# A change to a kernel

A Trainium2 kernel in raw Bass. Each change is traced through the code before it is run; then its result is given, and at the end why.

## The inputs

From the reference program:

~~~python
D_MODEL = 1024
BATCH = 1
SEQ = 1024
DEPTH = 1
DEC_BATCH = 1
DEC_SEQ = 512
PAST_LEN = 128
D_MIX = D_MODEL
HEAD_DIM = 64
CONV_W = 3 * D_MIX // 8
FOURIER_W = D_MIX // 4
SGU_W = D_MIX - CONV_W - FOURIER_W
CONV_HEADS = CONV_W // HEAD_DIM
FOURIER_GROUPS = FOURIER_W // HEAD_DIM
SGU_HEADS = SGU_W // HEAD_DIM
CONV_K = 3
CHUNK = 128
IN_W = 3 * CONV_W + FOURIER_W + 2 * SGU_W
SPLITS = (CONV_W, 2 * CONV_W, 3 * CONV_W, 3 * CONV_W + FOURIER_W, 3 * CONV_W + FOURIER_W + SGU_W)
N_EXPERTS = 16
CAPACITY_FACTOR = 2
D_EXPERT = D_MODEL
N_MOD = 6
EPS = 1e-6
kernel_name = 'hybrid_parallel_conv_fourier_sgu_ec_moe_encoder'
_drawn_inputs = setup_inputs
def setup_inputs(seed: int = 0) -> dict:
    key = jax.random.key(seed)
    ks = jax.random.split(key, 24)
    nrm = jax.random.normal
    f32 = jnp.float32
    return {
        'x_prompt': nrm(ks[0], (BATCH, SEQ, D_MODEL), f32),
        'x_sample': nrm(ks[1], (DEC_BATCH, DEC_SEQ, D_MODEL), f32),
        'c_prompt': nrm(ks[2], (BATCH, D_MODEL), f32),
        'c_sample': nrm(ks[3], (DEC_BATCH, D_MODEL), f32),
        'w_ada': nrm(ks[4], (DEPTH, D_MODEL, N_MOD * D_MODEL), f32) * (0.5 * D_MODEL ** -0.5),
        'b_ada': nrm(ks[5], (DEPTH, N_MOD * D_MODEL), f32) * 0.02,
        'g_mix': 1.0 + 0.02 * nrm(ks[6], (DEPTH, D_MODEL), f32),
        'w_in': nrm(ks[7], (DEPTH, D_MODEL, IN_W), f32) * D_MODEL ** -0.5,
        'conv_w': nrm(ks[8], (DEPTH, CONV_K, CONV_W), f32) * CONV_K ** -0.5,
        'g_sgu': 1.0 + 0.02 * nrm(ks[9], (DEPTH, SGU_W), f32),
        'w_spatial': nrm(ks[10], (DEPTH, SGU_HEADS, CHUNK, CHUNK), f32) * CHUNK ** -0.5,
        'b_spatial': 1.0 + 0.02 * nrm(ks[11], (DEPTH, SGU_HEADS, CHUNK), f32),
        'g_grp': 1.0 + 0.02 * nrm(ks[12], (DEPTH, D_MIX), f32),
        'w_out': nrm(ks[13], (DEPTH, D_MIX, D_MODEL), f32) * D_MIX ** -0.5,
        'g_ffn': 1.0 + 0.02 * nrm(ks[14], (DEPTH, D_MODEL), f32),
        'w_router': nrm(ks[15], (DEPTH, D_MODEL, N_EXPERTS), f32) * D_MODEL ** -0.5,
        'w_gate': nrm(ks[16], (DEPTH, N_EXPERTS, D_MODEL, D_EXPERT), f32) * D_MODEL ** -0.5,
        'w_up': nrm(ks[17], (DEPTH, N_EXPERTS, D_MODEL, D_EXPERT), f32) * D_MODEL ** -0.5,
        'w_down': nrm(ks[18], (DEPTH, N_EXPERTS, D_EXPERT, D_MODEL), f32) * D_EXPERT ** -0.5,
        'g_final': 1.0 + 0.02 * nrm(ks[19], (D_MODEL,), f32),
    }
def setup_inputs(seed=0):
    import zlib
    import numpy as np
    out = dict(_drawn_inputs(seed))
    spreads = {}
    factors = {'g_mix': 5.952,
     'g_sgu': 8.0,
     'b_spatial': 8.0,
     'g_grp': 8.0,
     'g_ffn': 8.0,
     'g_final': 2.829}
    for name, (base, spread) in spreads.items():
        noise = np.random.default_rng([zlib.crc32(name.encode()), seed]).standard_normal(out[name].shape)
        drawn = base * np.exp(spread * noise) if base else spread * noise
        out[name] = __import__('jax').numpy.asarray(drawn.astype(out[name].dtype))
    for name, factor in factors.items():
        out[name] = (out[name] * factor).astype(out[name].dtype)
    return out
~~~

## The kernel

This version passes the check below. Parts that the changes do not touch are left out, as marked.

~~~python
import numpy as np
import concourse.bass as bass
from concourse import mybir
P = 128
D = 1024
KB = D // P
W = (1024, 512)
BASE = (0, W[0])
TOK = sum(W)
NT = TOK // P
GT = 4
GW = GT * P
# ... lines 13 to 21 left out
NE = 16
CAP_P, CAP_S = 2 * W[0] // NE, 2 * W[1] // NE
CAP = CAP_P + CAP_S
CAPS = (CAP_P, CAP_S)
# ... lines 26 to 28 left out
CW = 256
N_CH = 12
RAW = 4
SPL = 6
# ... lines 33 to 43 left out
BLOCKS = (range(0, 3), range(3, 5), range(5, 8))
SPLIT_ORDER = [b for k in NORMS for b in BLOCKS[k]]
ROUTER = {2: (("tokens", 5), ("blocks", 6)), 3: (("logits", 6),), 4: (("tokens", 6), ("blocks", 7)), 5: (("logits", 7),),
# ... lines 47 to 51 left out
def z_steps(s):
    order = ["zf0", "zf1", "zv0", "ab0", "zv1", "vt0", "zv2", "vt1", "zu0", "vt2", "zu1", "zu2", "zc0", "sv0", "za0", "zb0",
             "zc1", "za1", "ssq2", "zb1", "zc2", "za2", "zb2"]
    out, blocks, ada = [], 0, 0
    for name in order:
        step = (name[:-1], int(name[-1]))
        out.append(step)
        if step[0] in COL:
            blocks += 1
            for _ in range(2 if s == 0 and blocks >= len(FIRST) else 0):
# ... lines 62 to 81 left out
def bank_events():
# ... lines 83 to 116 left out
    for s in range(2):
        for n, (kind, i) in enumerate(z_steps(s)):
# ... lines 119 to 141 left out
            for what, t in ROUTER.get(n, ()) if s else ():
                if what == "tokens":
                    job("lt", 0, t)
                if what == "blocks":
# ... lines 146 to 172 left out
                    job("ssq", s, 0)
            if t == 0:
                job("ssq", s, 1)
            if t >= 2 and (s, t) != (1, TL[1] - 1):
                job("lg", s, t - 2)
        if s == 0:
            x_blocks(1, 0, 0, 4)
            for kind, i in FIRST:
                opened(kind, 1, i, 0)
            x_blocks(1, 0, 4, KB)
            for kind, i in FIRST:
                filled(kind, 1, i, 0)
    job("lt", 1, 1)
    job("lg", 1, 2)
    job("lt", 1, 2)
    router_blocks(1, 3)
    job("lg", 1, 3)
    job("lt", 1, 3)
    for g in range(NG[1]):
        job("aff", 1, g)
    for k in range(GT):
        opened("xe", k)
    job("idx", 1)
    return events
def drainer_of(key):
    name = key[0]
    if name in ("adam", "mod", "ada"):
        return "dve_mod"
    if name == "ssq":
        return "dve_sums"
    if name == "h2T" and key[1] and key[2] in (TL[1] - 3, TL[1] - 2):
        return "act"
    if name in ("hT", "h2T"):
        return "act" if key[3] % 2 == 0 else "dve"
    if name == "ab":
        return "dve" if key[3] else "act"
    if name == "out":
        return "act" if key[3] == NORMS[0] and key[1:3] != (1, TL[1] - 1) else "dve"
    return "act" if name in ("zc", "zf", "zu", "zv", "vt", "lg", "even") else "dve"
ADA_HALF = {("adam", 0): 0, ("mod", 0): 1, ("adam", 1): 0, ("mod", 1): 1, ("ada", 0): 0, ("ada", 1): 1, ("ada", 2): 0,
            ("ada", 3): 1}
def bank_plan(events):
    home, before, user, now_open, left = {}, {}, {}, set(), {b: -1 for b in range(8)}
    last_ada = max(n for n, (what, key) in enumerate(events) if key in ADA_HALF)
    for n, (what, key) in enumerate(events):
# ... lines 218 to 220 left out
        elif key[0] == "xe":
# ... lines 222 to 234 left out
def dft_constants():
# ... lines 236 to 240 left out
        both = np.stack([np.cos(ang), -np.sin(ang)], 3) / np.sqrt(s * HD)
# ... lines 242 to 247 left out
    return {"dft_0": seq(W[0]), "dft_1": seq(W[1]), "dft_head": head.astype(np.float32),
            "ident": np.eye(P, dtype=np.float32)}
def encoder_kernel(nc, a, y_p, y_s):
    K = 1024
# ... lines 252 to 300 left out
    raw = at("raw", 0, [RAW, KB * CW])
    xe = at("xe", 32 * K, [2, D])
    xT = at("xT", 40 * K, [KB, 2 * CAP], F32R)
    hid = at("hid", 52 * K, [FB, 2 * CAP], F32R)
    whi = at("whi", 64 * K, [SPL, KB * CW], F32R)
    wlo = at("wlo", 112 * K, [SPL, KB * CW], F32R)
    gu_l = at("gu_l", 160 * K, [2, 2, CAP])
    gu = at("gu", 163 * K, [2, 2, CAP])
    sg = at("sg", 166 * K, [2, CAP])
    hidf = at("hidf", 167.5 * K, [2, CAP])
# ... lines 311 to 325 left out
    ident = small("ident_sb", [P])
# ... lines 327 to 357 left out
    ps = nc.alloc_psum_tensor("ps", [P, 8, GW], F32)
# ... lines 359 to 369 left out
    home, before = bank_plan(events)
# ... lines 371 to 383 left out
    def bank(*key):
        return ps[:, home[key], :]
    def ada_bank(*key):
        return bank(*key)[:, AW * ADA_HALF[key]:AW * (ADA_HALF[key] + 1)]
# ... lines 388 to 431 left out
    xe_in, scattered = sems("xe_in", "scattered")
# ... lines 433 to 443 left out
    w_hi, w_split = sems("w_hi", "w_split")
    t_filled, t_hi, t_lo = sems("t_filled", "t_hi", "t_lo")
    gu_filled, lo_copied, gu_summed = sems("gu_filled", "lo_copied", "gu_summed")
    silu_done, hid_done, hid_hi, hid_lo = sems("silu_done", "hid_done", "hid_hi", "hid_lo")
    d_used, ysl_copied, ye_sum, ye_ready, ye_free = sems("d_used", "ysl_copied", "ye_sum", "ye_ready", "ye_free")
    gate_cur, idx_cur, first_rows, prompt_in, prompt_hi, prompt_lo = sems(
        "gate_cur", "idx_cur", "first_rows", "prompt_in", "prompt_hi", "prompt_lo")
    ssf_ready, var_f, std_f, rsf_ready, fin_ready = sems("ssf_ready", "var_f", "std_f", "rsf_ready", "fin_ready")
    accg_in, rows_sum, ssr_ready, var_r, std_r, rows_ready, rows_out, root_set = sems(
        "accg_in", "rows_sum", "ssr_ready", "var_r", "std_r", "rows_ready", "rows_out", "root_set")
    x_of = (a["x_prompt"][0], a["x_sample"][0])
    seq_of = [0] * TL[0] + [1] * TL[1]
    def x_rows(tt):
        s = seq_of[tt]
        return x_of[s][P * (tt - T0[s]):P * (tt - T0[s] + 1), :]
    def out_rows(tt):
        s = seq_of[tt]
        return (y_p, y_s)[s][0, P * (tt - T0[s]):P * (tt - T0[s] + 1), :]
    w_in, w_ada, w_out = a["w_in"][0], a["w_ada"][0], a["w_out"][0]
    w_g = a["w_gate"][0].rearrange("e (k p) f -> e p k f", p=P)
    w_u = a["w_up"][0].rearrange("e (k p) f -> e p k f", p=P)
    w_d = a["w_down"][0].rearrange("e (k p) f -> e p k f", p=P)
    def first_of(k, first, end):
        return ps[:, k, 0:2 * CAP].rearrange("p (a n) -> p a n", a=2)[:, :, first:end]
    def load_chunk(eng, e, j):
        slot = raw[:, j % RAW, :]
        if j < 8:
            src = (w_g, w_u)[j % 2][e, :, :, CW * (j // 2):CW * (j // 2 + 1)]
            dst = slot.rearrange("p (k f) -> p k f", k=KB)
        else:
            src = w_d[e, :, 2 * (j - 8):2 * (j - 8) + 2, :]
            dst = slot.rearrange("p (k f) -> p k f", k=2)
        eng.dma_start(dst, src).then_inc(raw_in[j % RAW], 16)
    with nc.Block() as block:
        @block.sync
        def _(sp):
            for name, at_row, n in (("c_prompt", V_C, 8), ("c_sample", V_C + 8, 8), ("g_mix", V_GMIX, 8),
                                    ("g_grp", V_GGRP, 8), ("g_sgu", V_GSGU, 3)):
                sp.dma_start(rows[at_row:at_row + n, :], a[name].rearrange("a (b n) -> (a b) n", n=P)
                             ).then_inc(rows_in, 16)
            sp.dma_start(rows[V_CONV:V_CONV + 9, :], a["conv_w"].rearrange("a k (b n) -> (a k b) n", n=P)
                         ).then_inc(rows_in, 16)
            def load_stream(n):
                c = stream[n]
# ... lines 488 to 571 left out
            with sp.Fori(0, NE - 1) as e:
                for j in range(N_CH):
                    sp.wait_ge(w_split, e * N_CH + (j + 1))
# ... lines 575 to 579 left out
            for j in range(N_CH - RAW):
                sp.wait_ge(w_split, (NE - 1) * N_CH + j + 1)
# ... lines 582 to 585 left out
            sp.wait_ge(t_filled, NE * 4)
            for tt in range(NT):
                if 2 <= tt < 10 and tt % 2 == 0:
                    sp.wait_ge(w_split, (NE - 1) * N_CH + 8 + tt // 2)
# ... lines 590 to 598 left out
        def _(pool):
# ... lines 600 to 622 left out
            def gather(e, copies):
# ... lines 624 to 627 left out
                pool.indirect_dma_start(xe[:, 0, :], None, h2_d, bass.IndirectOffsetOnAxis(ap=icur[:, 0:1], axis=0)
                                        ).then_inc(xe_in, 16)
                pool.indirect_dma_start(xe[:, 1, 0:D // 2], None, h2_half,
# ... lines 631 to 635 left out
                pool.wait_ge(ye_ready, e * 3 + 3)
                pool.sem_inc(pool_tick, 1)
                pool.indirect_dma_start(acc_d, bass.IndirectOffsetOnAxis(ap=iscat[:, 0:1], axis=0), ye[:, 0, :],
                                        None, compute_op=ALU.add).then_inc(scattered, 16)
                pool.indirect_dma_start(acc_d, bass.IndirectOffsetOnAxis(ap=iscat[0:CAP_S, 1:2], axis=0),
                                        ye[0:CAP_S, 1, :], None, compute_op=ALU.add).then_inc(scattered, 16)
                pool.wait_ge(scattered, e * 32 + 32)
                pool.nop().then_inc(ye_free, 1)
            pool.wait_ge(routed, 3)
            wait_filled(pool, "out", 1, TL[1] - 1, 1, 1)
            for i in range(GT):
                pool.wait_ge(h2_out[i], 16 * TL[0] // GT)
            pool.tensor_copy(icur[:, 0:1], rowg[:, 0, 0:1]).then_inc(idx_cur, 1)
            pool.wait_ge(idx_cur, 1)
            pool.indirect_dma_start(xe[:, 0, :], None, h2_d[0:W[0], :],
                                    bass.IndirectOffsetOnAxis(ap=icur[:, 0:1], axis=0)).then_inc(xe_in, 16)
            for i in range(2):
                pool.wait_ge(x2_out[i], 16 * NT // 2)
# ... lines 654 to 659 stand in the diff
            pool.wait_ge(routed, 7)
            with pool.Fori(0, NE - 1) as e:
                pool.wait_ge(t_filled, e * 4 + 4)
                gather(e + 1, e * 2 + 2)
                scatter(e, e * 2 + 3)
            pool.tensor_copy(iscat[:, :], rowid[:, :, NE - 1:NE].rearrange("p a b -> p (a b)")).then_inc(idx_cur, 1)
            pool.wait_ge(gu_filled, NE * FB)
            pool.wait_ge(idx_cur, NE * 2)
            pool.indirect_dma_start(accg[:, 0, :], None, acc_d, bass.IndirectOffsetOnAxis(ap=iscat[:, 0:1], axis=0)
                                    ).then_inc(accg_in, 16)
            pool.indirect_dma_start(accg[0:CAP_S, 1, :], None, acc_d,
                                    bass.IndirectOffsetOnAxis(ap=iscat[0:CAP_S, 1:2], axis=0)).then_inc(accg_in, 16)
            pool.wait_ge(fin_out, 16 * NT)
            pool.wait_ge(rows_ready, 1)
            pool.indirect_dma_start(y_p[0], bass.IndirectOffsetOnAxis(ap=iscat[:, 0:1], axis=0), ye[:, 0, :], None
                                    ).then_inc(rows_out, 16)
            pool.wait_ge(rows_ready, 2)
            pool.indirect_dma_start(y_s[0], bass.IndirectOffsetOnAxis(ap=rowy[0:CAP_S, 0:1], axis=0),
                                    ye[0:CAP_S, 1, :], None).then_inc(rows_out, 16)
        @block.scalar
        def _(act):
# ... lines 681 to 689 left out
            def split_hi(c):
# ... lines 691 to 704 left out
                act.activation(dst, wraw[:, n % RS, :], ACT.Copy).then_inc(ws_hi, 1)
# ... lines 706 to 713 left out
            act.dma_start(ident[:, :], a["ident"]).then_inc(small_in, 16)
# ... lines 715 to 720 left out
            act.activation(silw[:, :, 0:2], silc[:, :].rearrange("p (s k) -> p k s", s=2), ACT.Copy
# ... lines 722 to 732 left out
            def hT_drains(s, g, pairs):
                act.wait_ge(gsm_ready, 2 if pairs.stop <= 2 else 4)
                cols = slice(GW * g, GW * (g + 1))
                for i in pairs:
# ... lines 737 to 741 left out
                    step(act.activation(tmp, bank("hT", s, g, 2 * i), ACT.Identity, bias=shift_of(s, 2 * i),
                                        scale=scale_of(s, 2 * i)))
                    after_step()
                    drain(act.activation(hT[s][:, 0, 2 * i, cols], tmp, ACT.Copy), "hT", s, g, 2 * i)
                    act.wait_ge(ht_mod, n + 1)
                    act.activation(hT[s][:, 0, 2 * i + 1, cols], ht_d[s][n % 2][:, :], ACT.Copy).then_inc(hT_hi, 1)
            def router_step(n):
                for what, t in ROUTER.get(n, ()):
                    if what == "blocks":
# ... lines 751 to 755 left out
            def squares(s, k, blocks):
                for b in blocks:
# ... lines 758 to 765 left out
            def mixers(s):
# ... lines 767 to 770 left out
                for g in range(NG[s]):
                    cols = slice(GW * g, GW * (g + 1))
                    for kind, i in FIRST:
                        wait_filled(act, kind, s, i, g)
                        drain(act.activation(zfT[s][:, i, cols], bank(kind, s, i, g), ACT.Copy), kind, s, i, g)
                for n, (kind, i) in enumerate(z_steps(s)):
# ... lines 777 to 785 left out
                    for g in range(NG[s]):
                        cols = slice(GW * g, GW * (g + 1))
                        if kind == "zc":
# ... lines 789 to 791 left out
                            drain(act.activation(zca[s][:, cols], bank("zc", s, i, g), ACT.Copy), "zc", s, i, g)
                        if kind == "zu":
# ... lines 794 to 797 left out
                            drain(act.activation(Y[s][:, 5 + i, cols], bank("zu", s, i, g), ACT.Gelu_apprx_tanh),
                                  "zu", s, i, g)
                        if kind == "zv":
# ... lines 801 to 804 left out
                            drain(act.activation(vF[s][:, m % 2, :], bank("zv", s, i, g), ACT.Gelu_apprx_tanh),
                                  "zv", s, i, g)
                        if kind == "vt":
# ... lines 808 to 810 left out
                            drain(act.activation(v[s][:, GT * g:GT * (g + 1), P * i:P * (i + 1)],
                                                 bank("vt", s, i, g).rearrange("p (a n) -> p a n", a=GT), ACT.Copy),
                                  "vt", s, i, g)
                    if kind == "ab":
                        if s:
                            act.wait_ge(h2_ready, T0[1])
                        for c in range(TL[s] // 2):
                            wait_filled(act, "ab", s, c, 0)
                            drain(act.activation(AB[s][:, c, 1, :, :, :].rearrange("p a b c -> p (a b c)"),
                                                 bank("ab", s, c, 0), ACT.Copy), "ab", s, c, 0)
# ... lines 821 to 833 left out
            def y_split_hi(s, blocks):
                for b in blocks:
                    act.activation(Yhl[s][:, :, b, 0, :], Y[s][:, b, :].rearrange("p (g n) -> p g n", n=GW), ACT.Copy,
                                   scale=VT[:, V_GGRP + b:V_GGRP + b + 1]).then_inc(y_hi, 1)
            def mixers_end(s):
# ... lines 839 to 850 left out
                for fb in range(2):
                    wait_filled(act, "even", s, fb)
                    drain(act.activation(Y[s][:, 3 + fb, half:2 * half].rearrange("p (k q) -> p q k", q=2),
                                         bank("even", s, fb)[:, 0:half].rearrange("p (q k) -> p q k", q=2), ACT.Copy),
# ... lines 855 to 863 left out
            def h2T_drain(s, t):
                for half in range(2):
# ... lines 866 to 869 left out
                    drain(act.activation(h2T[:, GT * half:GT * (half + 1), :].rearrange("p b n -> p (b n)"),
                                         bank("h2T", s, t, half), ACT.Copy), "h2T", s, t, half)
# ... lines 872 to 886 left out
            def lg_drain(s, t):
                wait_filled(act, "lg", s, t)
                wait_lgt_free(act, s, t)
                drain(act.activation(lgT[:, :], bank("lg", s, t)[:, 0:P], ACT.Copy), "lg", s, t)
            def residual(s):
                act.wait_ge(ones_set, 2)
                for t in range(TL[s]):
# ... lines 894 to 896 left out
                    for h in range(2) if tt < NT - 1 else ():
# ... lines 898 to 903 left out
                        drain(act.activation(x2[:, tt % 2, GW * h:GW * (h + 1)], bank("out", s, t, NORMS[0], h), ACT.Copy,
# ... lines 905 to 939 left out
                for g in range(NG[0]):
                    hT_drains(0, g, range(2 * half, 2 * half + 2))
                if not half:
                    split_next()
            mixers(0)
            mixers_end(0)
            residual(0)
            mixers(1)
            mixers_end(1)
            residual(1)
            softmax_exp(1)
            def split(e, j, free=None):
                act.wait_ge(raw_in[j % RAW], e * (16 * N_CH // RAW) + 16 * (j // RAW + 1))
                if free:
                    act.wait_ge(*free)
                act.activation(whi[:, j % SPL, :], raw[:, j % RAW, :], ACT.Copy).then_inc(w_hi, 1)
            def first_tokens_hi():
                for k in range(4):
                    act.wait_ge(prompt_in, k + 1)
                    act.activation(xT[:, k:k + 5:4, 0:CAP_P], first_of(k, 0, CAP_P), ACT.Copy).then_inc(prompt_hi, 1)
                for k in range(4):
                    act.wait_ge(t_filled, k + 1)
                    act.activation(xT[:, k:k + 5:4, CAP_P:CAP], first_of(k, CAP_P, CAP), ACT.Copy).then_inc(t_hi, 1)
            def tokens_hi(e):
                for k in range(4):
                    act.wait_ge(t_filled, e * 4 + (k + 1))
                    act.activation(xT[:, k:k + 5:4, 0:CAP],
                                   ps[:, k, 0:2 * CAP].rearrange("p (a n) -> p a n", a=2), ACT.Copy).then_inc(t_hi, 1)
            def hidden_hi(e, f):
                act.wait_ge(hid_done, e * FB + (f + 1))
                act.activation(hid[:, f, 0:CAP], hidf[:, f % 2, :], ACT.Copy).then_inc(hid_hi, 1)
            def final_square(t):
                act.wait_ge(fin_in[t], 16)
                if t:
                    act.wait_ge(ssf_ready, t)
                else:
                    act.wait_ge(ye_sum, NE)
                act.activation(ysl[:, :], fin[t][:, :], ACT.Square, accum_out=ssf[:, t:t + 1]).then_inc(ssf_ready, 1)
            def final_rsqrt(n):
                first, end = FIN_GROUPS[n]
                act.wait_ge(var_f, n + 1)
                act.activation(rsf[:, first:end], rsf[:, first:end], ACT.Sqrt).then_inc(std_f, 1)
            def expert(e, last=False):
                for f in range(FB):
                    b = 2 * (f % 2)
                    act.wait_ge(gu_filled, e * FB + (f + 1))
                    act.activation(gu_l[:, f % 2, :, :], ps[:, b:b + 2, CAP:2 * CAP], ACT.Copy).then_inc(lo_copied, 1)
                    if f:
                        hidden_hi(e, f - 1)
                    split(e, f + 4)
# ... lines 990 to 1003 left out
                if not last:
                    for i in range(2):
                        split(e + 1, i)
                    tokens_hi(e + 1)
                    for i in range(2):
                        split(e + 1, 2 + i, (d_used, e * 4 + (i + 1)))
                act.wait_ge(d_used, e * 4 + 4)
                act.activation(ysl[0:CAP_S, :].rearrange("p (a n) -> p a n", a=2), ps[CAP_S:2 * CAP_S, 6:8, :],
                               ACT.Copy).then_inc(ysl_copied, 1)
# ... lines 1013 to 1016 left out
            for i in range(2):
                split(0, i)
            first_tokens_hi()
            for i in range(2, 4):
                split(0, i)
# ... lines 1022 to 1031 left out
        def _(pe):
            order = [0]
            def open_bank(*key):
                assert events[order[0]] == ("open", key), (key, events[order[0]])
                order[0] += 1
                if before[key]:
                    wait_drained(pe, *before[key])
                return bank(*key)
# ... lines 1040 to 1045 left out
            def ada_mix(half):
                open_bank("adam", half)
# ... lines 1048 to 1053 left out
            def mod_columns(half):
                open_bank("mod", half)
                wait_drained(pe, "adam", half)
                for m in range(2):
                    tr = pe.transpose(ada_bank("mod", half)[:, P * m:P * (m + 1)], stage_m[:, half, P * m:P * (m + 1)],
                                      ident[:, :])
                fill(tr, "mod", half)
            def ada(c):
                n, k = c // KB, c % KB
                if k == 0:
                    open_bank("ada", n)
# ... lines 1065 to 1075 left out
            def x_blocks(s, g, first, end):
                pe.wait_ge(xn_ready, T0[s] + GT * (g + 1))
                for b in range(first, end):
                    out = open_bank("hT", s, g, b)
                    for t in range(GT):
                        tr = pe.transpose(out[:, P * t:P * (t + 1)], xg[s][:, g, t, P * b:P * (b + 1)], ident[:, :])
# ... lines 1082 to 1086 left out
            def z_first(s, g, i):
                if i == 0:
                    for kind, b in FIRST:
                        open_bank(kind, s, b, g)
                wait_pair(s, g, i)
                for k in (2 * i, 2 * i + 1):
                    for kind, b in FIRST:
# ... lines 1094 to 1096 left out
                        for w, h in ((0, 0), (0, 1), (1, 0)):
                            ins = mm(bank(kind, s, b, g), slot_of(c)[:, w, P * k:P * (k + 1)],
# ... lines 1099 to 1101 left out
            def w_in_block(s, kind, i):
                c = ("wi", s, kind, i)
                out = [open_bank(kind, s, i, g) for g in range(NG[s])]
# ... lines 1105 to 1114 left out
            def mixers(s):
                for i in range(KB // 2):
                    wait_pair(s, NG[s] - 1, i)
                for n, (kind, i) in enumerate(z_steps(s)):
# ... lines 1119 to 1123 left out
                    elif kind == "vt":
                        for g in range(NG[s]):
                            wait_drained(pe, "zv", s, i, g)
                            out = open_bank("vt", s, i, g)
                            for t in range(GT):
                                tr = pe.transpose(out[:, P * t:P * (t + 1)],
                                                  vF[s][:, (NG[s] * i + g) % 2, P * t:P * (t + 1)], ident[:, :])
                            fill(tr, "vt", s, i, g)
                    elif kind == "ab":
                        for g in range(NG[s]):
                            wait_drained(pe, "zf", s, 1, g)
                        for c in range(TL[s] // 2):
                            par, u = divmod(c, TL[s] // 4)
                            for half in range(2):
                                first = par + 2 * P * u + half * (W[s] // 2)
                                out = open_bank("ab", s, c, half)
# ... lines 1140 to 1148 left out
                    for what, t in ROUTER.get(n, ()) if s else ():
                        if what == "tokens":
                            router_tokens(0, t)
                        if what == "blocks":
# ... lines 1153 to 1157 left out
            def square_sums(s, k):
                pe.wait_ge(sq_added, 5 * s + {2: 2, 0: 4, 1: 5}[k])
                pe.wait_ge(ones_set, 1)
                out = open_bank("ssq", s, k)
# ... lines 1162 to 1164 left out
            def gating(s):
                pe.wait_ge(v_ready, T0[s] + TL[s])
                wait_drained(pe, "wsp", 1)
                for i in range(3):
                    for g in range(NG[s]):
                        out = open_bank("sv", s, i, g)
# ... lines 1171 to 1177 left out
            def sequence_dft(s):
                half, quarter, chunks = W[s] // 2, W[s] // 4, TL[s] // 4
                for par, name in enumerate(("even", "odd")):
                    out = [open_bank(name, s, fb) for fb in range(2)]
# ... lines 1182 to 1196 left out
            def w_out_tile(s, t):
                tile = slice(P * (t % GT), P * (t % GT + 1))
                for k in NORMS:
# ... lines 1200 to 1202 left out
                    blocks = BLOCKS[k]
                    out = [open_bank("out", s, t, k, h) for h in range(2)]
                    if t == 0:
                        pe.wait_ge(y_lo, KB * s + (6, 8, 3)[k])
                        if s == 0:
                            pe.wait_ge(ws_lo, max(split_n["wo", b] for b in blocks) + 1)
                    for b in blocks:
                        for y, w in ((0, 0), (0, 1), (1, 0)):
                            for h in range(2):
                                last = b == blocks[-1] and y == 1
                                ins = mm(out[h], Yhl[s][:, t // GT, b, y, tile], wo[:, b, w, GW * h:GW * (h + 1)],
                                         b == blocks[0] and y == w == 0, last)
# ... lines 1215 to 1218 left out
            def router_blocks(s, t):
                for half in range(2):
# ... lines 1221 to 1224 left out
                    out = open_bank("h2T", s, t, half)
                    for b in range(GT):
                        col = P * (GT * half + b)
                        tr = pe.transpose(out[:, P * b:P * (b + 1)], h2[:, t % GT, col:col + P], ident[:, :])
                    fill(tr, "h2T", s, t, half)
            def router_logits(s, t):
                out = open_bank("lg", s, t)
# ... lines 1232 to 1238 left out
            def router_tokens(s, t):
                out = open_bank("lt", s, t)
# ... lines 1241 to 1243 left out
            def affinity_rows(s):
                pe.wait_ge(aff_ready, s + 1)
                for g in range(NG[s]):
                    out = open_bank("aff", s, g)
                    for t in range(GT):
                        tr = pe.transpose(out[0:NE, P * t:P * (t + 1)], affm[s][:, GT * g + t, :], ident[:, :])
                    fill(tr, "aff", s, g)
            def index_columns(s):
                pe.wait_ge(topk_ready, s + 1)
                out = open_bank("idx", s)
                cap = CAPS[s]
                pe.transpose(out[0:cap, 0:NE], vals[0:NE, 0:cap], ident[0:NE, 0:NE])
                fill(pe.transpose(out[:, NE:2 * NE], idxf[0:NE, 0:P], ident[0:NE, 0:NE]), "idx", s)
            pe.wait_ge(rows_in, 16 * 6)
            pe.wait_ge(small_in, 16 * 2)
            out = open_bank("vec")
            fill(pe.transpose(out[:, 0:V_N], rows[0:V_N, :], ident[0:V_N, 0:V_N]), "vec")
            pe.wait_ge(wsp_in, 16)
            for n, heads in enumerate((range(4), range(4, N_SGU))):
                out = open_bank("wsp", n)
                for i, h in enumerate(heads):
                    tr = pe.transpose(out[:, P * i:P * (i + 1)], wsp6[:, h, :], ident[:, :])
# ... lines 1266 to 1304 left out
                        z_first(1, 0, i)
                        if i < 2:
                            x_blocks(1, 0, 2 * i + 4, 2 * i + 6)
            router_tokens(1, 1)
            router_logits(1, 2)
            router_tokens(1, 2)
            router_blocks(1, 3)
            router_logits(1, 3)
            router_tokens(1, 3)
            affinity_rows(1)
            def first_tokens():
                for k in range(4):
                    open_bank("xe", k)
                    pe.wait_ge(xe_in, 16)
                    for i in range(2):
                        cols = slice(P * (k + 4 * i), P * (k + 4 * i + 1))
                        tr = pe.transpose(ps[:, k, CAP * i:CAP * i + CAP_P], xe[:, 0, cols], ident[:, :])
                    tr.then_inc(prompt_in, 1)
            def sample_tokens():
                pe.wait_ge(xe_in, 32)
                for k in range(4):
                    pe.transpose(first_of(k, CAP_P, CAP), xe[:, 1, P * k:P * (k + 1)], ident[:, :]).then_inc(t_filled, 1)
                pe.wait_ge(prompt_lo, 4)
            first_tokens()
            index_columns(1)
            def tokens(e):
                pe.wait_ge(xe_in, e * 32 + 32)
                for k in range(4):
                    for i in range(2):
                        cols = slice(P * (k + 4 * i), P * (k + 4 * i + 1))
                        pe.transpose(ps[:, k, CAP * i:CAP * i + CAP_P], xe[:, 0, cols], ident[:, :])
                    both = ps[:, k, 0:2 * CAP].rearrange("p (a n) -> p a n", a=2)[:, :, CAP_P:CAP]
                    pe.transpose(both, xe[:, 1, P * k:P * (k + 1)], ident[:, :]).then_inc(t_filled, 1)
            def product(out, slot, f):
                for k in range(KB):
                    w = slice(CW * k + P * (f % 2), CW * k + P * (f % 2) + P)
                    if k:
                        pe.matmul(out[:, 0:CAP], wlo[:, slot, w], xT[:, k, 0:CAP], start=False, stop=False,
                                  skip_group_check=True)
                    mm = pe.matmul(out[:, 0:2 * CAP], whi[:, slot, w], xT[:, k, :], start=k == 0, stop=k == KB - 1,
                                   skip_group_check=True)
                    if not k:
                        pe.matmul(out[:, 0:CAP], wlo[:, slot, w], xT[:, k, 0:CAP], start=False, stop=False,
                                  skip_group_check=True)
                return mm
            def down(e, k):
                for f in (2 * k, 2 * k + 1):
                    part = slice(0, CAP_P), slice(2 * CAP - CAP_P, 2 * CAP)
                    start, stop = f == 0, f == FB - 1
                    for n in range(2):
                        w = slice(D * (f % 2) + GW * n, D * (f % 2) + GW * (n + 1))
                        pe.matmul(ps[:, 4 + n, :], hid[:, f, part[0]], whi[:, (8 + k) % SPL, w], start=start, stop=False)
                        pe.matmul(ps[:, 4 + n, :], hid[:, f, part[0]], wlo[:, (8 + k) % SPL, w], start=False, stop=False)
                    for n in range(2):
                        w = slice(D * (f % 2) + GW * n, D * (f % 2) + GW * (n + 1))
                        pe.matmul(ps[:, 4 + n, :], hid[:, f, part[1]], whi[:, (8 + k) % SPL, w], start=False, stop=stop)
                    both = hid[:, f, CAP_P:CAP_P + 2 * CAP_S]
                    for n in range(2):
                        w = slice(D * (f % 2) + GW * n, D * (f % 2) + GW * (n + 1))
                        pe.matmul(ps[:, 6 + n, :], both, whi[:, (8 + k) % SPL, w], start=start, stop=False)
                        mm = pe.matmul(ps[:, 6 + n, :], both, wlo[:, (8 + k) % SPL, w], start=False, stop=stop)
                mm.then_inc(d_used, 1)
            def expert(e, last=False):
                for f in range(FB):
                    c, b = f // 2, 2 * (f % 2)
                    if f == 0:
                        pe.wait_ge(t_lo, e * 4 + 4)
                    if f >= 2:
                        pe.wait_ge(gu_summed, e * FB + (f - 1))
                    if f % 2 == 0:
                        pe.wait_ge(w_split, e * N_CH + (2 * c + 1))
                    product(ps[:, b, :], 2 * c % SPL, f)
                    if f % 2 == 0:
                        pe.wait_ge(w_split, e * N_CH + (2 * c + 2))
                    product(ps[:, b + 1, :], (2 * c + 1) % SPL, f).then_inc(gu_filled, 1)
                for k in range(4):
                    pe.wait_ge(w_split, e * N_CH + (9 + k))
# ... lines 1382 to 1394 left out
        def _(dve):
# ... lines 1396 to 1403 left out
            def split_lo(c):
                dve.wait_ge(ws_hi, split_n[c] + 1)
                pair_of = wo[:, c[1], :, :] if c[0] == "wo" else slot_of(c)
                dve.tensor_tensor(pair_of[:, 1, :], wraw[:, raw_n[c] % RS, :], pair_of[:, 0, :].bitcast(F32),
                                  ALU.subtract).then_inc(ws_lo, 1)
# ... lines 1409 to 1417 left out
            step(dve.tensor_tensor(sel[:, :], ident[:, 0:NE], ident[:, 32:32 + NE], ALU.add))
            for j in (2, 3):
                after_step()
                ins = dve.tensor_tensor(sel[:, :], sel[:, :], ident[:, 32 * j:32 * j + NE], ALU.add)
                step(ins) if j < 3 else ins.then_inc(sel_ready, 1)
            wait_filled(dve, "vec")
            drain(dve.tensor_copy(VT[:, :], bank("vec")[:, 0:V_N]), "vec")
# ... lines 1425 to 1441 left out
            def hT_drains(s, g, pairs):
                cols = slice(GW * g, GW * (g + 1))
                for i in pairs:
# ... lines 1445 to 1447 left out
                    dve.tensor_scalar(tmp, bank("hT", s, g, b), scale_of(s, b), shift_of(s, b),
                                      ALU.mult, ALU.add).then_inc(ht_mod, 1)
                    wait_drained(dve, "hT", s, g, b - 1)
                    dve.tensor_tensor(hT[s][:, 1, b - 1, cols], ht_a[s][n % 2][:, :],
                                      hT[s][:, 0, b - 1, cols].bitcast(F32), ALU.subtract).then_inc(hT_lo, 1)
                    dve.wait_ge(hT_hi, n + 1)
                    drain(dve.tensor_tensor(hT[s][:, 1, b, cols], tmp, hT[s][:, 0, b, cols].bitcast(F32),
                                            ALU.subtract), "hT", s, g, b)
# ... lines 1456 to 1483 left out
            def ab_drains(s):
                for c in range(TL[s] // 2):
# ... lines 1486 to 1488 left out
                    step(dve.tensor_tensor(both[0], both[1], bank("ab", s, c, 1), ALU.add))
                    after_step()
                    drain(dve.tensor_tensor(both[1], both[1], bank("ab", s, c, 1), ALU.subtract), "ab", s, c, 1)
# ... lines 1492 to 1497 left out
            def rs_var(s, k):
                tiles = slice(T0[s], T0[s] + TL[s])
                wait_filled(dve, "ssq", s, k)
                drain(dve.tensor_scalar(rsy[:, tiles, k], bank("ssq", s, k)[:, 0:TL[s]],
# ... lines 1502 to 1508 left out
            def mixers(s, between):
# ... lines 1510 to 1513 left out
                for n, (kind, i) in enumerate(z_steps(s)):
# ... lines 1515 to 1524 left out
                    for g in range(NG[s]):
                        cols = slice(GW * g, GW * (g + 1))
                        if kind == "za":
                            wait_filled(dve, "za", s, i, g)
                            wait_drained(dve, "zc", s, i, g)
                            drain(dve.tensor_tensor(zca[s][:, cols], bank("za", s, i, g), zca[s][:, cols], ALU.mult),
                                  "za", s, i, g)
                        if kind == "zb":
                            wait_filled(dve, "zb", s, i, g)
                            drain(dve.tensor_tensor(Y[s][:, i, cols], bank("zb", s, i, g), cv[s][:, cols], ALU.mult),
# ... lines 1535 to 1553 left out
            def gating(s):
                dve.wait_ge(bsp_in, 16 * N_SGU)
                for i in range(3):
                    for g in range(NG[s]):
# ... lines 1558 to 1561 left out
                        step(dve.scalar_tensor_tensor(
                            out=svt[:, :].rearrange("p (a n) -> p a n", a=GT),
                            in0=bank("sv", s, i, g).rearrange("p (a n) -> p a n", a=GT),
# ... lines 1565 to 1571 left out
            def y_split_lo(s, blocks):
                for b in blocks:
                    n_y[0] += 1
                    dve.wait_ge(y_hi, n_y[0])
                    dve.scalar_tensor_tensor(out=Yhl[s][:, :, b, 1, :],
                                             in0=Y[s][:, b, :].rearrange("p (g n) -> p g n", n=GW),
                                             scalar=VT[:, V_GGRP + b:V_GGRP + b + 1],
                                             in1=Yhl[s][:, :, b, 0, :].bitcast(F32), op0=ALU.mult, op1=ALU.subtract
                                             ).then_inc(y_lo, 1)
            def mixers_end(s):
# ... lines 1582 to 1589 left out
                for fb in range(2):
                    wait_filled(dve, "odd", s, fb)
                    wait_drained(dve, "even", s, fb)
                    o = bank("odd", s, fb)[:, 0:half].rearrange("p (q k) -> p q k", q=2)
# ... lines 1594 to 1596 left out
                    drain(dve.tensor_tensor(e, e, o, ALU.subtract), "odd", s, fb)
# ... lines 1598 to 1603 left out
            def h2T_drain(s, t):
# ... lines 1605 to 1608 left out
                drain(dve.tensor_copy(h2T[:, GT:KB, :].rearrange("p b n -> p (b n)"), bank("h2T", s, t, 1)),
                      "h2T", s, t, 1)
            def lt_drain(s, t):
                wait_filled(dve, "lt", s, t)
                drain(dve.tensor_copy(L[s][:, t, :], bank("lt", s, t)[:, 0:NE]), "lt", s, t)
            def last_tile():
# ... lines 1615 to 1620 left out
                for k in NORMS:
                    to = x if k == NORMS[0] else h
                    for n, cols in enumerate(half):
                        wait_filled(dve, "out", s, t, k, n)
                        drain(dve.scalar_tensor_tensor(out=to[:, cols], in0=bank("out", s, t, k, n),
# ... lines 1626 to 1650 left out
            def residual(s):
                dve.wait_ge(gtm_in, 16 * (s + 1))
                for t in range(TL[s]):
# ... lines 1654 to 1663 left out
                    for k, before in zip(NORMS[1:], NORMS):
# ... lines 1665 to 1667 left out
                        for h in range(2):
# ... lines 1669 to 1671 left out
                            drain(dve.scalar_tensor_tensor(out=o, in0=bank("out", s, t, k, h),
# ... lines 1673 to 1703 left out
            def softmax(s):
# ... lines 1705 to 1708 left out
                dve.tensor_tensor(L2[s][:, :, :], L[s][:, 0:n, :], smax[:, 0:n, :].to_broadcast([P, n, NE]), ALU.subtract
# ... lines 1710 to 1717 left out
            def aff_drains(s):
# ... lines 1719 to 1722 left out
                for g in range(NG[s]):
                    wait_filled(dve, "aff", s, g)
                    for q in range(2):
                        first, end = max(GW * g, half * q), min(GW * (g + 1), half * (q + 1))
                        if first < end:
                            ins = dve.tensor_copy(aff[HALF_AT * q:HALF_AT * q + NE, first - half * q:end - half * q],
                                                  bank("aff", s, g)[0:NE, first - GW * g:end - GW * g])
# ... lines 1730 to 1740 left out
            def topk_end(s):
# ... lines 1742 to 1750 left out
                step(dve.tensor_tensor(i0, i0, where, ALU.subtract))
# ... lines 1752 to 1761 left out
            def chosen(s):
# ... lines 1763 to 1770 left out
                if s:
                    dve.tensor_scalar(icur[:, 1:2], bank("idx", 1)[:, NE:NE + 1], 2.0, halfrow[:, 0:1], ALU.mult, ALU.add
                                      ).then_inc(first_rows, 1)
                dve.tensor_copy(gates[0:cap, s, :], bank("idx", s)[0:cap, 0:NE]).then_inc(routed, 1)
                dve.tensor_scalar(rowid[0:cap, s, :], bank("idx", s)[0:cap, NE:2 * NE], float(BASE[s]), None, ALU.add
                                  ).then_inc(routed, 1)
                if s:
                    dve.tensor_scalar(rowg[:, 1, :], bank("idx", 1)[:, NE:2 * NE], 2.0, halfrow[:, 0:1], ALU.mult, ALU.add
                                      ).then_inc(routed, 1)
                else:
                    dve.tensor_copy(rowg[:, 0, :], bank("idx", 0)[:, NE:2 * NE]).then_inc(routed, 1)
                if s:
                    dve.tensor_copy(rowy[0:cap, :], bank("idx", 1)[0:cap, 2 * NE - 1:2 * NE]).then_inc(routed, 1)
# ... lines 1784 to 1802 left out
            for n, (h0, h1) in enumerate(((0, 4), (4, N_SGU))):
                wait_filled(dve, "wsp", n)
                drain(dve.tensor_copy(wspT[:, h0:h1, :].rearrange("p a n -> p (a n)"),
                                      bank("wsp", n)[:, 0:P * (h1 - h0)]), "wsp", n)
# ... lines 1807 to 1816 left out
            def routing_of_prompt(n):
                for what, t in ROUTER.get(n, ()):
                    if what == "tokens":
                        lt_drain(0, t)
                    if what == "blocks":
                        h2T_drain(0, t)
                if n == SOFTMAX_STEP:
                    for j in range(2, GT):
                        dve.wait_ge(h2_out[j], 16 * TL[0] // GT)
                    softmax(0)
                if n == AFF_STEP:
                    aff_drains(0)
                for _ in range(ROUNDS.get(n, 0)):
                    topk_eight(0, n_round[0])
                    n_round[0] += 1
            def first_tokens_lo(k):
                dve.wait_ge(prompt_hi, k + 1)
                dve.tensor_tensor(xT[:, k:k + 5:4, CAP:CAP + CAP_P], first_of(k, 0, CAP_P),
                                  xT[:, k:k + 5:4, 0:CAP_P].bitcast(F32), ALU.subtract).then_inc(prompt_lo, 1)
            n_round = [0]
            mixers(1, routing_of_prompt)
            assert n_round[0] == CAP_P // 8
            mixers_end(1)
            residual(1)
            softmax(1)
# ... lines 1842 to 1849 stand in the diff
                dve.wait_ge(w_hi, e * N_CH + (j + 1))
                dve.tensor_tensor(wlo[:, j % SPL, :], raw[:, j % RAW, :], whi[:, j % SPL, :].bitcast(F32), ALU.subtract
                                  ).then_inc(w_split, 1)
            def tokens_lo(e):
                for k in range(4):
                    dve.wait_ge(t_hi, e * 4 + (k + 1))
                    dve.tensor_tensor(xT[:, k:k + 5:4, CAP:2 * CAP],
                                      ps[:, k, 0:2 * CAP].rearrange("p (a n) -> p a n", a=2),
                                      xT[:, k:k + 5:4, 0:CAP].bitcast(F32), ALU.subtract).then_inc(t_lo, 1)
            def hidden_lo(e, f):
                dve.wait_ge(hid_hi, e * FB + (f + 1))
                for dst, src in ((CAP, slice(CAP_P, CAP)), (CAP + CAP_S, slice(0, CAP_P))):
                    n = src.stop - src.start
                    dve.tensor_tensor(hid[:, f, dst:dst + n], hidf[:, f % 2, src], hid[:, f, src].bitcast(F32), ALU.subtract
                                      ).then_inc(hid_lo, 1)
            def outputs(e):
                dve.tensor_copy(gcur[:, :], gates[:, :, bass.ds(e, 1)].rearrange("p a b -> p (a b)")
                                ).then_inc(gate_cur, 1)
# ... lines 1868 to 1881 left out
            def expert(e, last=False):
                for f in range(FB):
                    b = 2 * (f % 2)
                    dve.wait_ge(lo_copied, e * FB + (f + 1))
                    dve.tensor_tensor(gu[:, f % 2, :, :], ps[:, b:b + 2, 0:CAP], gu_l[:, f % 2, :, :], ALU.add).then_inc(gu_summed, 1)
                    if f:
                        hidden_lo(e, f - 1)
                    split(e, f + 4)
# ... lines 1890 to 1892 left out
                if not last:
                    for i in range(2):
                        split(e + 1, i)
                    tokens_lo(e + 1)
                    for i in range(2):
                        split(e + 1, 2 + i)
# ... lines 1899 to 1920 left out
            def last_outputs():
# ... lines 1922 to 1929 left out
                dve.wait_ge(ye_free, NE)
                dve.wait_ge(d_used, e * 4 + 4)
                for n in range(2):
                    cols = slice(GW * n, GW * (n + 1))
                    dve.scalar_tensor_tensor(out=ye[:, 0, cols], in0=ps[:, 4 + n, :], scalar=gcur[:, 0:1],
                                             in1=gtf_b[:, 0, cols], op0=ALU.mult, op1=ALU.mult).then_inc(ye_ready, 1)
                dve.wait_ge(ye_ready, e * 3 + 2)
                dve.wait_ge(accg_in, 32)
                dve.tensor_tensor(ye[:, 0, :], ye[:, 0, :], accg[:, 0, :], ALU.add).then_inc(rows_sum, 1)
                dve.wait_ge(ysl_copied, NE)
                y = ye[0:CAP_S, 1, :]
                dve.tensor_tensor(y.rearrange("p (a n) -> p a n", a=2), ps[0:CAP_S, 6:8, :],
                                  ysl[0:CAP_S, :].rearrange("p (a n) -> p a n", a=2), ALU.add).then_inc(ye_sum, 1)
                dve.wait_ge(ye_sum, NE + 1)
                dve.scalar_tensor_tensor(out=y, in0=y, scalar=gcur[0:CAP_S, 1:2], in1=gtf_b[0:CAP_S, 1, :],
                                         op0=ALU.mult, op1=ALU.mult).then_inc(ye_ready, 1)
                dve.wait_ge(ye_ready, e * 3 + 3)
                dve.tensor_tensor(y, y, accg[0:CAP_S, 1, :], ALU.add).then_inc(rows_sum, 1)
# ... lines 1948 to 1955 stand in the diff
                                  xT[:, k:k + 5:4, CAP_P:CAP].bitcast(F32), ALU.subtract).then_inc(t_lo, 1)
            for i in range(2, 4):
                split(0, i)
            dve.wait_ge(gtf_in, 32)
            with dve.Fori(0, NE - 1) as e:
                expert(e)
            expert(NE - 1, last=True)
            last_outputs()
_INS = ["x_prompt", "x_sample", "c_prompt", "c_sample", "w_ada", "b_ada", "g_mix", "w_in", "conv_w", "g_sgu",
        "w_spatial", "b_spatial", "g_grp", "w_out", "g_ffn", "w_router", "w_gate", "w_up", "w_down", "g_final"]
_OUTS = [(1, w, D) for w in W]
def kernel(**inputs):
    import concourse.bacc as bacc
    from concourse.bass_utils import run_bass_kernel_spmd
    nc = bacc.Bacc("TRN2", target_bir_lowering=False, num_devices=1)
    sent, aps = {}, {}
    arrays = {name: np.ascontiguousarray(inputs[name]) for name in _INS} | dft_constants()
    for name, x in arrays.items():
        sent[f"in_{name}"] = x
        aps[name] = nc.dram_tensor(f"in_{name}", x.shape, mybir.dt.from_np(x.dtype), kind="ExternalInput").ap()
    outs = [nc.dram_tensor(f"out_{i}", s, F32, kind="ExternalOutput").ap() for i, s in enumerate(_OUTS)]
    encoder_kernel(nc, aps, *outs)
    r = run_bass_kernel_spmd(nc, [sent], core_ids=[0])
    return tuple(r.results[0][f"out_{i}"] for i in range(2))
~~~

## The check

Each version is built for the chip and then run in the instruction-level simulator with its race detector on. The run must end, and the outputs must be finite and agree with the reference within bounds. A version can fail by a data race, a semaphore race, a deadlock, NaN or inf, wrong values, a read of memory that it has not written, or a refusal by the build. The simulator fills memory that was never written with NaN and refuses most reads of bytes that still belong to an earlier tile.

## Change 1, to the kernel above

~~~diff
--- before.py
+++ after.py
@@ -654,6 +654,8 @@
             for i in range(GT):
                 pool.wait_ge(h2_out[i], 16 * NT // GT)
             pool.nop().then_inc(ye_free, 1)
+            pool.wait_ge(w_hi, 1)
+            pool.tensor_tensor(wlo[:, 0, :], raw[:, 0, :], whi[:, 0, :].bitcast(F32), ALU.subtract).then_inc(w_split, 1)
             pool.wait_ge(first_rows, 1)
             pool.indirect_dma_start(xe[:, 1, 0:D // 2], None, h2_half,
                                     bass.IndirectOffsetOnAxis(ap=icur[:, 1:2], axis=0)).then_inc(xe_in, 16)
@@ -1842,8 +1844,6 @@
             aff_drains(1)
             for n in range(CAP_S // 8):
                 topk_eight(1, n)
-                if n < 4:
-                    first_tokens_lo(n)
             topk_end(1)
             chosen(1)
             def split(e, j):
@@ -1948,8 +1948,10 @@
                 for n in range(2):
                     rows_final(n)
             dve.memset(tick[:, 0:1], 0.0).then_inc(ye_sum, 1)
-            for i in range(2):
-                split(0, i)
+            dve.wait_ge(w_split, 1)
+            split(0, 1)
+            for k in range(4):
+                first_tokens_lo(k)
             for k in range(4):
                 dve.wait_ge(t_hi, k + 1)
                 dve.tensor_tensor(xT[:, k:k + 5:4, CAP + CAP_P:2 * CAP], first_of(k, CAP_P, CAP),
~~~

### Trace

1. The hunks.
- Hunk 1 (Pool): adds `pool.wait_ge(w_hi, 1)` and a `tensor_tensor` that reads `raw[:, 0, :]` and `whi[:, 0, :]`, writes `wlo[:, 0, :]` and increments `w_split`.
- Hunk 2 (DVE): removes `first_tokens_lo(n)`, n = 0..3, from the top-k loop. It touches `prompt_hi`, `prompt_lo`, PSUM banks 0-3 and `xT`.
- Hunk 3 (DVE): drops `split(0, 0)`, adds `dve.wait_ge(w_split, 1)` before `split(0, 1)`, and places the four `first_tokens_lo(k)` after it.

2. Legality on Pool. All three operands are SBUF, each [128, KB·CW = 2048], starting at partition 0; no PSUM is touched. The output `wlo` is declared `F32R`. The Trainium skill does not say whether GpSimd may write float32r from a `tensor_tensor`, so a refusal is neither shown nor excluded.

3. Inputs of the Pool split. ACT's `split(0, 0)` waits `raw_in[0] >= 0 + 16·1`, then writes `whi[:, 0, :]` and increments `w_hi` to 1. Pool's wait on `w_hi >= 1` follows that write and, through ACT, the load of `raw` slot 0. ACT reaches this after `softmax_exp(1)` and needs nothing later from Pool in the printed lines. No cycle here.

4. Output `wlo[:, 0, :]`, at 112 KiB. `at(...)` places buffers at fixed offsets, so earlier phases may own those bytes. DVE used to write them after `chosen(1)`; Pool now writes them once ACT is past `softmax_exp(1)` and the waits `h2_out[i] >= 16·NT//GT` are met. The earlier buffers' offsets are left out (lines 252-300), so whether DVE's top-k data lie there cannot be read.

5. Count of `w_split`. Value 1 comes from Pool. DVE's first increment, in `split(0, 1)`, stands behind `dve.wait_ge(w_split, 1)`, so it gives 2. Totals are unchanged: 12 per expert, 192 at the end. PE's waits for 1 and 2 at e = 0, f = 0 and SP's wait `e·12 + j + 1` before reloading `raw` each still name one increment. That closes the semaphore question.

6. Cycle from moving `first_tokens_lo`? It needs `prompt_hi`, from ACT's `first_tokens_hi`, which needs `prompt_in` from PE's `first_tokens()`, issued before `index_columns(1)`. `sample_tokens` increments `t_filled` four times and only then waits `prompt_lo >= 4`. DVE reaches `first_tokens_lo` after `w_split >= 1` and `w_hi >= 2`; ACT issues both splits before `first_tokens_hi`. The `idx` bank is opened in the plan after the four `xe` banks. Every wait can be met unless its `before` entry says otherwise, and that part of `bank_plan` is left out.

7. What ordered DVE's reads of banks 0-3 before the change? `first_tokens_lo(k)` reads `first_of(k, 0, CAP_P)`: bank k, columns 0:128 and 192:320, all 128 partitions. It ran before `topk_end(1)` and `chosen(1)`. `chosen(1)` increments `first_rows`; Pool waits on it and gathers `xe[:, 1]`, raising `xe_in` to 32; `sample_tokens` waits `xe_in >= 32`. The old placement therefore put those reads ahead of PE's sample transposes, with ACT's prompt copies ahead as well through `prompt_hi`.

8. After the change. `sample_tokens` writes `first_of(k, CAP_P, CAP)`: bank k, columns 128:192 and 320:384. Its only wait before the transposes is `xe_in >= 32`; `pe.wait_ge(prompt_lo, 4)` comes after them. DVE runs `chosen(1)`, the memset, `split(0, 1)`, then reads bank 0 waiting only on `prompt_hi >= 1`, and bank 3 on `prompt_hi >= 4`. Neither depends on `t_filled`. After `first_rows`, the DVE path and the Pool-gather-PE path run side by side, and nothing orders the transposes after `first_tokens_lo`. PE's write and DVE's read of bank k are unordered for k = 0..3.

9. Do disjoint columns save it? The Trainium skill, "PSUM — Partial Sum Buffer", states that two engines on one bank and quadrant at the same time collide even at different addresses, and that guarding must go by bank and quadrant, not by address. Both accesses span all four quadrants. This is a bank conflict.

10. ACT against PE. ACT's prompt copies from bank k also lose the chain of step 7, since `first_rows` no longer follows `prompt_hi`; no printed line restores it.

11. ACT against DVE. ACT's second loop reads bank k after `t_filled >= k + 1`. It was ordered behind DVE's `first_tokens_lo(k)` through steps 7's chain; now it is a third unordered pair of engines on the same bank.

12. Later users. `product` at e = 0 writes banks 0-3 after `prompt_lo >= 4` and `t_lo >= 4`, so `xT` is complete and the banks are read out. Values are unchanged.

13. Weighing. The semaphore counts hold and no deadlock shows. A refusal of the float32r output on Pool would come first, but no printed line establishes it. The missing order between `sample_tokens`' transposes and `first_tokens_lo` on banks 0-3 is structural, present on every schedule. The forecast is a data race, reported as a PSUM bank conflict at the first expert's tokens.

Verdict before the run: it fails with a data race (chance of passing: 12 in 100).

### Result

The version failed with a data race.

~~~text
PsumBankConflict: PSUM bank conflict (core 0): PE WRITE(ps) and the earlier DVE READ(ps) both use PSUM bank 0, partitions 0-31, and nothing orders them: the earlier instruction is DVE instruction #527 and engine PE is only synchronized with DVE instructions through #524.
Prior Instruction I-6701 : DVE TensorTensor wait:S[prompt_hi]>=1 out=[dt.float32r@xT_129_set+192:[[3072, 128], [1536, 2], [1, 128]]] in=[dt.float32@ps_set:[[4096, 128], [192, 2], [1, 128]], dt.float32@xT_129_set:[[3072, 128], [1536, 2], [1, 128]]] op=AluOpType.subtract  update:S[prompt_lo]++1
Current Instruction I-4780 :  PE Matmult wait:S[xe_in]>=32 out=[dt.float32@ps_set+128:[[4096, 128], [192, 2], [1, 64]]] in=[dt.float32@ident_sb_155_set:[[128, 128], [1, 128]], dt.float32@xe_128_set+1024:[[2048, 128], [1, 128]]] start_tensor_calc=True stop_tensor_calc=True is_transpose=True tile_size=(128, 128) tile_position=(0, 0)  update:S[t_filled]++1
~~~

## Trying a fix

Steps 7 to 9 found this. I-4780 is `sample_tokens`' bank 0 transpose after `xe_in>=32`; I-6701, DVE #527, is `first_tokens_lo(0)`, beyond PE's knowledge, #524. Hunks 2 and 3 removed the order, so `prompt_lo >= 4` must precede all four transposes; this also covers ACT's copies.

~~~diff
--- before.py
+++ after.py
@@ -1324,8 +1324,8 @@
                     tr.then_inc(prompt_in, 1)
             def sample_tokens():
+                pe.wait_ge(prompt_lo, 4)
                 pe.wait_ge(xe_in, 32)
                 for k in range(4):
                     pe.transpose(first_of(k, CAP_P, CAP), xe[:, 1, P * k:P * (k + 1)], ident[:, :]).then_inc(t_filled, 1)
-                pe.wait_ge(prompt_lo, 4)
             first_tokens()
             index_columns(1)
~~~

`prompt_lo >= 4` orders all DVE prompt reads before PE writes, and each DVE read already follows ACT's `prompt_hi`. DVE reaches `first_tokens_lo` without needing `t_filled`, so no cycle appears. No count changes. Pool's split precedes its wait on `first_rows` and so ran before the reported conflict. A hidden conflict over `wlo` slot 0 or a left-out line remains possible, but the printed waits through `w_split` and `t_lo` order later uses. Chance of passing: 90 in 100.

The patched version passed the check.

The pass confirms that `prompt_lo >= 4` ahead of the transposes orders the bank users without a deadlock; it was not run on a chip. The patch cures the fault and keeps the whole change. It gives up the overlap of PE's sample transposes with DVE's `first_tokens_lo`. A wait for `k + 1` before bank k's transpose would order each bank too, but no run tested it. Neither the Pool split nor the move was tested alone.

## Why change 1 failed

The rule comes from the Trainium skill, "PSUM — Partial Sum Buffer": two engines that access one bank and quadrant at the same time collide, even at disjoint columns. In the passing kernel the reads preceded `chosen(1)`, whose `first_rows` increment releases Pool's gather and so `xe_in >= 32`.

By that page, an overlap on a chip raises a collision error and can corrupt the reads (not run).

The trace in hindsight. Steps 7 to 9 decided it, and they hold. The message names only the pair of PE and DVE; the further pairs of steps 10 and 11 were not reported. The patched version leaves the sample transposes in banks 0-3 and orders both pairs: `prompt_lo >= 4` stands behind ACT's prompt copies through `prompt_hi`, and ACT's second reads wait on `t_filled`, which PE now raises only after DVE's reads. Step 2's doubt is settled for this check: the build accepted Pool's write to `wlo`, and the patched version keeps it. Steps 4 and 6 rested on left-out lines; the patched version keeps the Pool split and the late `first_tokens_lo`, with no race or deadlock in the simulator.

To carry over. When a PSUM access moves later in an engine's program, list the semaphore increments it used to precede and check whether another engine's access to the same bank, read or write, relied on that chain. Compare by bank and quadrant, not by column.
